# A change to a kernel

A Trainium2 kernel in raw Bass. Each change is traced through the code before it is run; then its result is given, and at the end why.

## The inputs

From the reference program:

~~~python
D_MODEL = 1024
BATCH = 1
SEQ = 128
DEPTH = 1
DEC_BATCH = 1
DEC_SEQ = 128
PAST_LEN = 128
GRID_W = 64
EPS = 1e-6
SSM_WIDTH = D_MODEL // 2
SSM_GROUP = 16
SSM_GROUPS = SSM_WIDTH // SSM_GROUP
SSM_STATE = 64
MLA_HEADS = 8
QK_NOPE = 64
QK_ROPE = 32
V_DIM = 64
Q_RANK = 384
KV_RANK = 256
MLA_WIDTH = MLA_HEADS * V_DIM
MIX_WIDTH = SSM_WIDTH + MLA_WIDTH
IN_WIDTH = SSM_WIDTH + Q_RANK + KV_RANK + QK_ROPE
IN_SPLITS = (SSM_WIDTH, SSM_WIDTH + Q_RANK, SSM_WIDTH + Q_RANK + KV_RANK)
ROPE_BASE = 10000.0
Q_BLOCK = 128
N_KEYS = 128
N_EXPERTS = N_KEYS * N_KEYS
PEER_HEADS = 8
PEER_TOPK = 16
KEY_DIM = 128
TOKEN_BLOCK = 128
kernel_name = "hymba_s5_mla_peer_prefix_dit"
F32 = jnp.float32
~~~

The reference program's inputs, by name, type and shape:

~~~text
x_prompt: float32 [1, 128, 1024]
x_sample: float32 [1, 128, 1024]
c: float32 [1, 1024]
cache_ckv: float32 [1, 1, 128, 256]
cache_krope: float32 [1, 1, 128, 32]
state_ssm: float32 [1, 1, 2, 2, 32, 64]
c_ctx: float32 [1024]
w_mod: float32 [1, 1024, 6144]
b_mod: float32 [1, 6144]
norm1: float32 [1, 1024]
w_in: float32 [1, 1024, 1184]
ssm_lam_re: float32 [1, 2, 32, 64]
ssm_lam_im: float32 [1, 2, 32, 64]
ssm_log_dt: float32 [1, 2, 32]
ssm_b_re: float32 [1, 2, 32, 64, 16]
ssm_b_im: float32 [1, 2, 32, 64, 16]
ssm_c_re: float32 [1, 2, 32, 16, 64]
ssm_c_im: float32 [1, 2, 32, 16, 64]
ssm_d: float32 [1, 512]
w_glu: float32 [1, 512, 512]
q_norm: float32 [1, 384]
w_uq: float32 [1, 384, 768]
kv_norm: float32 [1, 256]
w_uk: float32 [1, 256, 512]
w_uv: float32 [1, 256, 512]
w_out: float32 [1, 1024, 1024]
norm2: float32 [1, 1024]
w_query: float32 [1, 1024, 2048]
sub_keys: float32 [1, 8, 2, 128, 128]
u_table: float32 [1, 16384, 1024]
v_table: float32 [1, 16384, 1024]
final_norm: float32 [1024]
~~~

## The kernel

This version passes the check below. Parts that the changes do not touch are left out, as marked.

~~~python
import math
from contextlib import ExitStack
import numpy as np
import concourse.bass as bass
from concourse import mybir
F32 = mybir.dt.float32
U32 = mybir.dt.uint32
ALU = mybir.AluOpType
ACT = mybir.ActivationFunctionType
AX = mybir.AxisListType
P = 128
G = 2
D = 1024
KD = D // P
EPS = 1e-6
SSM = 512
SG, SN, SP_ = 32, 64, 16
TILES = SG * SN // P
DT = 2 * TILES
NC = SSM // P
STEP = 4
CHUNKS = P // STEP
SL = CHUNKS + 1
POWERS = 10
QR, KVR, ROPE, NOPE, VD = 384, 256, 32, 64, 64
# ... lines 26 to 28 left out
SCALE = QK ** -0.5
PH, TOPK, NKEYS = 8, 16, 128
# ... lines 31 to 38 left out
PAGE = 2048
# ... lines 40 to 43 left out
LOW = -3.0e38
TWO_PI = 6.283185
PAGES = [(f"mod0.{k}", (0, 1, 2, 3, 4, 5, 0, 1)[k]) for k in range(8)]
PAGES += [("in_u.0", 2), ("in_u.1", 3), ("qkv.0", 4), ("qkv.1", 5), ("qkv.2", 0), ("mod1.0", 1), ("uq", 6), ("ukv", 7)]
PAGES += [(f"mod1.{k}", 1 + k % 3) for k in range(1, 8)] + [("glu", 3), ("out0.1", 1), ("out0.0", 2)]
# ... lines 49 to 54 stand in the diff
def row_plan():
    free = [15, 3, 4, 5, 2, 13]
    arriving = {12: 0, 36: 15, 70: 6, 71: 7, 82: 1, 83: 14, 88: 8}
    rows, before, uses, queue = [], [], [], [(p, None) for p in free]
    count = {}
# ... lines 60 to 75 left out
def bank_plan():
# ... lines 77 to 97 left out
    order += [(f"acc_{g}_{h}", 2 * g + h) for g in range(G) for h in range(2)]
    plan, uses = {}, [0] * 8
    for name, bank in order:
        uses[bank] += 1
        plan[name] = (bank, uses[bank])
# ... lines 103 to 110 stand in the diff
    plan = bank_plan()
    ROW, ROW_BEFORE, ROW_USE = row_plan()
    with ExitStack() as ctx:
        def sb(name, shape, dt=F32):
            return ctx.enter_context(nc.sbuf_tensor(name, shape, dt))
        def sem(name):
            return ctx.enter_context(nc.semaphore(name))
        WIN0 = 8 * PAGE
        Y0 = WIN0 + 128 + 4096
# ... lines 120 to 122 left out
        MEM = U0 + 1024
        TOK1 = 15 * PAGE
        mem = sb("mem", [P, MEM])
# ... lines 126 to 131 left out
        modrow = sb("modrow", [P, 3, 512])
        brow = sb("brow", [P, 512])
        scol = sb("scol", [P, KD, 32])
        krope = sb("krope", [P, 3, ROPE])
        cqT1 = sb("cqT1", [P, QR])
        ones0 = sb("ones0", [P, 2 * SL])
# ... lines 138 to 144 stand in the diff
            cut[name] = consts[:, at:at + n]
            at += n
        ccol = cut["ccol"].rearrange("p (k g) -> p k g", k=KD)
# ... lines 148 to 154 stand in the diff
        o = [0]
        def part(n):
            o[0] += n
            return small[:, o[0] - n:o[0]]
        msx, rstd = part(2), part(2)
        ms_a, rstd_a = part(4), part(4)
        ms_2, rstd_2 = part(2), part(2)
# ... lines 162 to 168 stand in the diff
        krt = part(2 * ROPE).rearrange("p (i a d) -> p i a d", i=2, a=1)
        ssum, rsum = part(2), part(2)
        idx = part(PICKS * G).bitcast(U32)
        gate = part(PICKS * G)
        o = [12 * PAGE + DEEP * P]
        def part(n):
            o[0] += n
            return mem[:, o[0] - n:o[0]]
# ... lines 177 to 183 left out
        def page(n):
            return mem[:, PAGE * n:PAGE * n + PAGE]
        o = [6 * PAGE]
        def early(n):
            o[0] += n
            return mem[:, o[0] - n:o[0]]
        bm = early(2 * DT * SP_).rearrange("p (r a q) -> p r a q", r=2, q=SP_)
# ... lines 191 to 197 stand in the diff
        spare = mem[:, Z0:Z0 + 2048].rearrange("p (a k q) -> p a k q", a=DT, k=STEP)
        tabs = mem[:, TAB0:U0].rearrange("p (s a n) -> p s a n", s=2, a=DT)
        ut = mem[:, U0:MEM].rearrange("p (c j n) -> p c j n", c=NC, j=4)
        xpow = late[:, 0:4096].rearrange("p (r a k q) -> p r a k q", r=2, a=DT, k=STEP)
        dec = late[:, 4096:4096 + 2 * WORK // 4].rearrange("p (b a n) -> p b a n", b=2, a=8)
        cm = late[:, 5152:6176].rearrange("p (r a q) -> p r a q", r=2, q=SP_)
        toep = late[:, 5152:6176].rearrange("p (c j n) -> p c j n", c=NC, j=4)
# ... lines 205 to 210 left out
        uT = h[:, 1, :].rearrange("p (g c t) -> p g c t", g=G, c=NC)
        ygh = uT
        kvb, ckv_out = h[:, 0, 0:KVR], h[:, 0, KVR:2 * KVR]
        kern = h[:, 0, 512:512 + NC * 112].rearrange("p (c n) -> p c n", c=NC)
# ... lines 215 to 252 left out
        def row_of(pick):
            return page(ROW[pick])
        filled = [sem(f"bank{b}_filled") for b in range(8)]
        emptied = [sem(f"bank{b}_emptied") for b in range(8)]
# ... lines 257 to 264 stand in the diff
            sem(n) for n in ("silu_ready", "dt_ready", "lrp_ready", "mag_ready", "arg_ready", "sine_ready", "coef_used"))
        angle_ready, tab_ready, xpow_ready, x0_ready, lag0_ready, ypow_ready = (
            sem(n) for n in ("angle_ready", "tab_ready", "xpow_ready", "x0_ready", "lag0_ready", "ypow_ready"))
        sqx_ready, rstdx_ready, xn_ready = sem("sqx_ready"), sem("rstdx_ready"), sem("xn_ready")
        cols_ready = sem("cols_ready")
        sqa_ready, rstda_ready, latent_ready, ckv_ready, krope_ready = (
            sem(n) for n in ("sqa_ready", "rstda_ready", "latent_ready", "ckv_ready", "krope_ready"))
        rad4_ready, dec_ready, bu_ready, bu_used, prod_ready, v_ready, g_ready, qd_ready, qp_ready, last_ready = (
            sem(n) for n in ("rad4_ready", "dec_ready", "bu_ready", "bu_used", "prod_ready", "v_ready", "g_ready",
                             "qd_ready", "qp_ready", "last_ready"))
        sum_ready, out_used, cols2_ready, rootd_ready = (sem(n) for n in ("sum_ready", "out_used", "cols2_ready", "rootd_ready"))
        y_ready, ysb_ready, ysh_ready, y_read, yg_ready, ygh_ready, ssm_ready = (
            sem(n) for n in ("y_ready", "ysb_ready", "ysh_ready", "y_read", "yg_ready", "ygh_ready", "ssm_ready"))
        q_ready, k_ready, nb_ready, exp_ready, rr_ready, probs_ready = (
            sem(n) for n in ("q_ready", "k_ready", "nb_ready", "exp_ready", "rr_ready", "probs_ready"))
        g1_ready, sq2_ready, rstd2_ready, h2_ready, g2_ready = (
            sem(n) for n in ("g1_ready", "sq2_ready", "rstd2_ready", "h2_ready", "g2_ready"))
        scores_ready, best_ready, gexp_ready, idx_ready, gates_ready = (
            sem(n) for n in ("scores_ready", "best_ready", "gexp_ready", "idx_ready", "gates_ready"))
        row_landed = {p: sem(f"row{p}_landed") for p in sorted(set(ROW))}
        dots_ready, gel_ready, wts_ready, diag_ready, row_free, row_added = (
            sem(n) for n in ("dots_ready", "gel_ready", "wts_ready", "diag_ready", "row_free", "row_added"))
        sqf_ready, rstdf_ready, y_out_ready, stored = sem("sqf_ready"), sem("rstdf_ready"), sem("y_out_ready"), sem("stored")
        ckv_stored, ssm_stored = sem("ckv_stored"), sem("ssm_stored")
        block = ctx.enter_context(nc.Block())
        def bank(name):
            return psum[:, plan[name][0], :]
# ... lines 292 to 294 left out
        def wait_emptied(eng, name):
            b, n = plan[name]
            eng.wait_ge(emptied[b], n)
# ... lines 298 to 307 left out
        def chunks(ap, d):
            return ap[:, :, ::-1] if d else ap
# ... lines 310 to 321 left out
        def _(sp):
            def wait_used(name):
                if name in MOD:
                    sp.wait_ge(mod_used, MOD.index(name) + 1)
                else:
                    wait_filled(sp, LAST_USE[name])
            def load(name):
                n, at_ = ORDER[name], page_at(name)
# ... lines 330 to 333 left out
                sp.dma_start(page(at_)[:, 0:src.shape[1]], src).then_inc(landed[at_], 16)
            sp.dma_start(consts[:, :], consts_in).then_inc(consts_here, 16)
            sp.dma_start(powers.rearrange("p a k -> p (a k)"), powers_in).then_inc(powers_in_, 16)
            sp.dma_start(bm.rearrange("p r a q -> p (r a q)"), bmat).then_inc(b_in, 16)
            for k in range(2):
                load(f"mod0.{k}")
            sp.dma_start(x[:, 0, :], x_prompt).then_inc(x_in, 16)
            sp.dma_start(x[:, 1, :], x_sample).then_inc(x_in, 16)
# ... lines 342 to 348 stand in the diff
            load("in_u.0")
            load("in_u.1")
            sp.dma_start(krope[:, 1, :], cache_krope).then_inc(late_in, 16)
            wait_filled(sp, "xT_0_1")
            sp.dma_start(kvb, kv_norm.to_broadcast([P, KVR])).then_inc(kvb_in, 16)
            for name in ("qkv.0", "qkv.1", "qkv.2", "mod1.0"):
                load(name)
            sp.wait_ge(coef_used, 1)
            load("uq")
            sp.dma_start(page(0)[:, 1344:1728], w_uq[:, 1920:2304]).then_inc(uq_tail_in, 16)
            load("ukv")
            for n in range(ORDER["mod1.1"], ORDER["mod2a.0"]):
# ... lines 361 to 372 stand in the diff
            for g, y in enumerate((y_prompt, y_sample)):
                sp.wait_ge(y_out_ready, g + 1)
                sp.dma_start(y, h[:, g, :]).then_inc(stored, 16)
            sp.wait_ge(stored, 2 * 16)
            sp.wait_ge(ckv_stored, 2 * 16)
            sp.wait_ge(ssm_stored, 16)
        @block.tensor
        def _(pe):
            def start(name):
                b, n = plan[name]
                if n > 1:
                    pe.wait_ge(emptied[b], n - 1)
                return psum[:, b, :]
            def finish(ins, name):
                ins.then_inc(filled[plan[name][0]], 1)
# ... lines 388 to 397 stand in the diff
                out = start(name) if k == 0 else bank(name)
                arrived(f"mod{q}.{k}")
                w = weight(f"mod{q}.{k}", 512, 4)
                for j in range(4):
                    mm = pe.matmul(out[32 * j:32 * j + 32, :], scol[:, k, :], w[:, j, :], start=k == 0, stop=k == KD - 1,
                                   tile_position=(0, 32 * j))
                if k < KD - 1:
                    mm.then_inc(mod_used, 1)
                else:
# ... lines 407 to 416 stand in the diff
                for k in range(2):
                    for j in range(2):
                        at_ = 64 * k + 32 * j
                        mm = pe.matmul(out[at_:at_ + 32, :], scol[:, 2 * i + k, :], w[:, 2 * k + j, :],
                                       start=i == 0, stop=i == 3, tile_position=(0, at_))
                if i < 3:
                    mm.then_inc(mod_used, 1)
                else:
# ... lines 425 to 441 stand in the diff
            def transposes(name, sources, rows=P):
                out = start(name)
                for i, src in enumerate(sources):
                    mm = pe.transpose(out[0:rows, P * i:P * i + P], src, ident)
                finish(mm, name)
            def input_weights(c):
                if c == 0:
# ... lines 449 to 459 stand in the diff
                for k in range(KD):
                    arrived(f"in_u.{k // 4}")
# ... lines 462 to 480 stand in the diff
                pe.wait_ge(ypow_ready, 2)
                out = start("K")
                for c in range(NC):
                    for d, at_, lo, hi in ((0, 3, 0, 4), (1, 0, 2, 5), (1, 3, 5, 6)):
                        for r in range(2):
                            for j in range(4):
                                a, o_ = 8 * c + 4 * d + j, 112 * c + SP_ * at_
                                mm = pe.matmul(out[32 * j:32 * j + 32, o_:o_ + SP_ * (hi - lo)], x0[:, a, r, :],
                                               ypow[:, r, a, lo:hi, :].rearrange("p k q -> p (k q)"),
                                               start=c == 0 and d == 0 and r == 0, stop=c == NC - 1 and lo == 5 and r == 1,
                                               tile_position=(0, 32 * j))
                finish(mm, "K")
            def toeplitz(half):
                if half == 0:
# ... lines 495 to 501 stand in the diff
                wait_emptied(pe, f"W_{u}_1")
                wait_emptied(pe, f"Us_{u}")
# ... lines 504 to 527 stand in the diff
                for j in range(4):
                    for d in range(2):
                        a = 4 * d + j
                        for r in range(2):
                            for e in range(2):
                                es = slice(64 * e, 64 * e + 64)
                                mm = pe.matmul(out[es, 64 * j:64 * j + 64], ypow[es, r, 8 * u + a, 1:5, :].rearrange("p k q -> p (k q)"),
# ... lines 535 to 648 left out
            def columns_turned():
                wait_emptied(pe, "mq1")
# ... lines 651 to 703 left out
            def first_scores(half):
                wait_emptied(pe, f"qry_0_0{'ab'[half]}")
# ... lines 706 to 722 left out
            pe.wait_ge(consts_here, 16)
# ... lines 724 to 732 left out
            wait_emptied(pe, "mq0")
# ... lines 734 to 758 left out
            pe.wait_ge(bu_used, NC)
# ... lines 760 to 778 left out
            y_spread(2)
            quad_step(1, 7)
            y_local(3)
            y_carried(3)
# ... lines 783 to 795 stand in the diff
            wait_emptied(pe, "at0")
            out_projection(0, 0, range(4, 8), first=True)
            out_projection(0, 1, range(4, 8), first=True)
            pair_step("a", 2)
# ... lines 800 to 808 left out
            pe.wait_ge(y_read, NC)
# ... lines 810 to 823 left out
            for pick in range(PICKS * G):
# ... lines 825 to 881 left out
                elif pick in (104, 105, 106, 107):
                    if pick == 104:
                        wait_emptied(pe, "mq2b")
# ... lines 885 to 888 left out
        def _(act):
            n = [0]
            def step(ins):
                n[0] += 1
                ins.then_inc(act_step, 1)
                act.wait_ge(act_step, n[0])
            def evacuate(dst, src, name):
                wait_filled(act, name)
                empties(act.copy(dst, src), name)
# ... lines 898 to 901 left out
            def hT_from(g, q):
                wait_filled(act, f"xT_{g}_{q}")
                act.wait_ge(cols_ready, 1)
                for i in range(4):
                    k = 4 * q + i
                    ins = act.activation(hT[:, k, P * g:P * g + P], bank(f"xT_{g}_{q}")[:, P * i:P * i + P], ACT.Identity,
                                         bias=bcol[:, g, k:k + 1], scale=acol[:, g, k:k + 1])
                    if i == 3:
# ... lines 910 to 916 stand in the diff
                evacuate(ut[:, c, :, :], bank(f"Us_{c}")[:, 0:256].rearrange("p (j n) -> p j n", j=4), f"Us_{c}")
            def latent_squares(g):
                for i, (name, width) in enumerate(((f"cq_{g}", QR), (f"kv_{g}", KVR))):
                    wait_filled(act, name)
                    act.activation(att[g].cqn[:, 0:width] if i == 0 else att[g].ckvn[:, g, :], bank(name)[:, 0:width], ACT.Square,
                                   accum_out=ms_a[:, 2 * g + i:2 * g + i + 1]).then_inc(sqa_ready, 1)
                act.copy(krope[:, 2 * g, :], bank(f"cq_{g}")[:, QR:QR + ROPE]).then_inc(krope_ready, 1)
# ... lines 924 to 958 left out
            def key_ropes(g):
                a = att[g]
                if g:
                    act.wait_ge(krope_ready, 3)
                    act.wait_ge(late_in, 16)
                for b in range(a.blocks):
                    act.copy(a.ktok[:, b, :, NOPE:QK], krope[:, a.b0 + b:a.b0 + b + 1, :].to_broadcast([P, HEADS, ROPE])).then_inc(k_ready, 1)
# ... lines 966 to 972 left out
            def attention_exp(g):
# ... lines 974 to 976 left out
                for i in range(HEADS):
                    q = i // a.per
                    ins = act.activation(a.probs[:, w * i:w * i + w], bank(f"s_{g}_{q}")[:, w * (i % a.per):w * (i % a.per) + w], ACT.Exp,
                                         bias=nb[:, i:i + 1], scale=SCALE, accum_out=rs[:, i:i + 1])
# ... lines 981 to 994 left out
            def y_evac(u):
                act.wait_ge(y_ready, u + 1)
                act.copy(ysb[:, u % 2, :, :], psum[:, 4 + u % 2, 0:256].rearrange("p (j n) -> p j n", j=4)).then_inc(ysb_ready, 1)
            def spread_evac(v, g, half, dst, signal):
                evacuate(dst[:, 512 * half:512 * half + 512], bank(f"row_{v}_{g}_{half}"), f"row_{v}_{g}_{half}")
                wait_emptied(act, f"row_{v}_{g}_{half}")
                act.sem_inc(signal, 1)
            def root_spread(g):
                act.wait_ge(rstd2_ready, g + 1)
                act.activation(root_diag[g], ident, ACT.Copy, scale=rstd_2[:, g:g + 1]).then_inc(rootd_ready, 1)
            def normed_evac(g, q):
                wait_filled(act, f"h2T_{g}_{q}")
                act.wait_ge(cols2_ready, 1)
                for i in range(4):
                    k = 4 * q + i
                    ins = act.activation(hT[:, k, P * g:P * g + P], bank(f"h2T_{g}_{q}")[:, P * i:P * i + P], ACT.Identity,
                                         bias=bcol[:, g, k:k + 1], scale=acol[:, g, k:k + 1])
# ... lines 1012 to 1037 left out
            def weigh(pick):
# ... lines 1039 to 1052 left out
                act.activation(diag[:, slot, :], ident, ACT.Copy, scale=wts[:, cut_]).then_inc(diag_ready, 1)
            act.wait_ge(consts_here, 16)
# ... lines 1055 to 1062 left out
            act.activation(cang, cang, ACT.Sin, scale=-TWO_PI, bias=half_pi[:, :]).then_inc(sine_ready, 1)
            act.wait_ge(x_in, 32)
# ... lines 1065 to 1074 left out
            act.wait_ge(c_in, 16)
# ... lines 1076 to 1081 left out
            act.activation(tabs[:, 0, :, :], tabs[:, 0, :, :], ACT.Sin, scale=-TWO_PI, bias=half_pi[:, :]).then_inc(tab_ready, 1)
# ... lines 1083 to 1224 left out
        def _(pool):
            n = [0]
            def step(ins):
                n[0] += 1
                ins.then_inc(pool_step, 1)
                pool.wait_ge(pool_step, n[0])
            pool.memset(brow[:, :], 0.0).then_inc(pool_set, 1)
            pool.wait_ge(pool_set, 1)
            step(pool.memset(half_pi[:, :], math.pi / 2.0))
            step(pool.memset(half_neg[:, :], -0.5))
            pool.memset(scol[:, :, :], 0.0).then_inc(pool_set, 1)
# ... lines 1236 to 1241 stand in the diff
            def inverse_root(out, src, width, sem_, count, signal):
                pool.wait_ge(sem_, count)
                for lo, hi, w in width:
                    step(pool.tensor_scalar(src[:, lo:hi], src[:, lo:hi], 1.0 / w, EPS, ALU.mult, ALU.add))
                pool.tensor_tensor(out, src, half_neg[:, 0:src.shape[1]], ALU.pow).then_inc(signal, 1)
            inverse_root(rstd, msx, [(0, 2, D)], sqx_ready, 2, rstdx_ready)
            pool.wait_ge(mag_ready, 1)
            for u in range(2):
                pool.tensor_tensor(dec[:, u, :, :], ones0[:, :].unsqueeze(1).to_broadcast([P, 8, 2 * SL]),
                                   rad4[:, 8 * u:8 * u + 8].unsqueeze(2).to_broadcast([P, 8, 2 * SL]), ALU.mult).then_inc(rad4_ready, 1)
# ... lines 1252 to 1254 left out
            for e in range(2):
                es = slice(64 * e, 64 * e + 64)
# ... lines 1257 to 1277 left out
            def s5_turns(u):
                for r, (k, tab) in enumerate(((1, 1), (3, 0))):
                    pool.wait_ge(qd_ready, 2 * u + r + 1)
                    pool.tensor_tensor(view(u, k), view(u, k), table(u, tab, 0, SL), ALU.mult).then_inc(qp_ready, 1)
                for r in range(2):
                    pool.wait_ge(qp_ready, 2 * u + 2)
                    pool.tensor_tensor(view(u, r), view(u, r), view(u, 2 + r), ALU.add).then_inc(sum_ready, 1)
# ... lines 1285 to 1289 left out
            def available(page_, pick):
                if page_ == 15:
                    if pick == 0:
                        pool.wait_ge(mod_used, MOD.index("mod2b.2") + 1)
                    else:
                        wait_filled(pool, "at1")
                elif page_ == 3:
                    pool.wait_ge(mod_used, MOD.index("mod2b.3") + 1)
                elif page_ in (4, 5):
                    wait_filled(pool, "kv_1")
                elif page_ in (2, 13):
                    pool.wait_ge(out_used, 1 + (2, 13).index(page_))
# ... lines 1302 to 1342 left out
        def _(dve):
            n = [0]
            def step(ins):
                n[0] += 1
                ins.then_inc(dve_step, 1)
                dve.wait_ge(dve_step, n[0])
            def tt(out, a, b, op):
                step(dve.tensor_tensor(out, a, b, op))
            def by_power(v):
                return v.unsqueeze(2).to_broadcast([P, DT, POWERS])
            dve.wait_ge(consts_here, 16)
            dve.wait_ge(dt_ready, 1)
            tt(lr, lre, dtv, ALU.mult)
            dve.wait_ge(powers_in_, 16)
# ... lines 1357 to 1399 left out
            dve.wait_ge(b_in, 16)
            for r, op in ((0, ALU.subtract), (1, ALU.add)):
                tt(xpow[:, r, :, :, :], mat(bm, r), coef(cre), ALU.mult)
                tt(spare, mat(bm, 1 - r), coef(cim), ALU.mult)
                ins = dve.tensor_tensor(xpow[:, r, :, :, :], xpow[:, r, :, :, :], spare, op)
# ... lines 1405 to 1414 left out
            for half in range(2):
                ks = slice(4 * half, 4 * half + 4)
# ... lines 1417 to 1430 left out
            dve.wait_ge(c_in, 16)
# ... lines 1432 to 1442 left out
            def s5_products(u):
# ... lines 1444 to 1446 left out
                for k, (r, tab, d_) in enumerate(((0, 0, 0), (1, 1, 0), (1, 0, 0), (0, 1, 0))):
                    dve.tensor_tensor(view(u, k)[:, :, :, 1:SL], psum[:, r, :].rearrange("p (a g n) -> p a g n", a=8, g=G),
                                      table(u, tab, 1, SL), ALU.mult).then_inc(prod_ready, 1)
                dve.wait_ge(prod_ready, 4 * u + 4)
                dve.sem_inc(bu_used, 1)
            def s5_scans(u):
# ... lines 1453 to 1456 left out
                for r in range(2):
                    dve.wait_ge(v_ready, 2 * u + r + 1)
                    dve.tensor_tensor_scan(work[u][:, 2 * r + 1, :], dec[:, u % 2, :, :].rearrange("p a n -> p (a n)"),
                                           work[u][:, 2 * r, :], 0.0, ALU.mult, ALU.add).then_inc(g_ready, 1)
            def s5_turns(u):
                dve.wait_ge(g_ready, 2 * u + 2)
                dve.tensor_tensor(view(u, 0), view(u, 1), table(u, 0, 0, SL), ALU.mult).then_inc(qd_ready, 1)
                for g in range(G):
                    ins = dve.scalar_tensor_tensor(view(u, 2)[:, :, g, :], view(u, 3)[:, :, g, :], -1.0, tabs[:, 1, 8 * u:8 * u + 8, :],
                                                   ALU.mult, ALU.mult)
                ins.then_inc(qd_ready, 1)
            def skip(c):
                dve.wait_ge(ysh_ready, c + 1)
                dve.scalar_tensor_tensor(yT[:, c, :, :], uT[:, :, c, :], dcol[:, c:c + 1],
                                         psum[:, 4 + c % 2, 256:512].rearrange("p (g t) -> p g t", g=G),
                                         ALU.mult, ALU.add).then_inc(y_read, 1)
            def gated(g):
                dve.wait_ge(ygh_ready, 1)
                wait_emptied(dve, f"glu{g}")
                dve.scalar_tensor_tensor(ygh[:, 1, :, :] if g else mixT[:, 0:4, 0:P], th, 1.0, ygh[:, g, :, :],
                                         ALU.add, ALU.mult).then_inc(ssm_ready, 1)
# ... lines 1478 to 1487 left out
            def probs_scaled(g):
# ... lines 1489 to 1491 left out
                dve.tensor_tensor(pv, pv, rr.unsqueeze(2).to_broadcast([P, HEADS, a.blocks * P]), ALU.mult).then_inc(probs_ready, 1)
            def residual(g, half):
# ... lines 1494 to 1498 left out
                tt(x[:, g, cut_], x[:, g, cut_], tmpB[g][:, cut_], ALU.add)
            def norm_columns():
                wait_filled(dve, "mcs")
                wait_filled(dve, "mcc")
                sh = bank("mcs").rearrange("p (q j c) -> p c q j", q=4, j=4)
# ... lines 1504 to 1513 stand in the diff
            def normed_first():
                wait_filled(dve, "h2T_0_0")
                for k in range(4):
                    ins = dve.tensor_scalar(hT[:, k, 0:P], bank("h2T_0_0")[:, P * k:P * k + P], acol[:, 0, k:k + 1], bcol[:, 0, k:k + 1],
                                            ALU.mult, ALU.add)
                    if k == 3:
                        empties(ins, "h2T_0_0")
            def square_sum(g):
                dve.tensor_tensor_reduce(out=tmpB[g], in0=x[:, g, :], in1=x[:, g, :], scale=1.0, scalar=0.0,
                                         op0=ALU.mult, op1=ALU.add, accum_out=ms_2[:, g:g + 1]).then_inc(sq2_ready, 1)
                dve.wait_ge(sq2_ready, g + 1)
            def rotary(dst, src, tmp, heads, tail):
# ... lines 1526 to 1528 left out
                for r in range(2):
                    for s_ in range(2):
                        at_, of = 16 * r + 8 * s_, 16 * r + 8 * (1 - s_)
# ... lines 1532 to 1539 left out
            def tables_searched(u, heads=(0, 2)):
                dve.wait_ge(scores_ready, heads[1] if u == 0 else SCORED.index(u) + 1)
# ... lines 1542 to 1555 left out
            def pairs_second(u, heads=(0, 2)):
                lo, hi = heads
                top8([cand2[:, a, :] for a in range(hi - lo)], cand2, best[:, lo:hi], pos[:, lo:hi], 8)
                ins = dve.tensor_tensor(gates(u)[:, lo:hi], best[:, lo:hi], best[:, lo:hi, 0:1].to_broadcast([P, hi - lo, TOPK]),
# ... lines 1560 to 1578 left out
            def number(u, heads=(0, 2), ranks=(0, TOPK)):
# ... lines 1580 to 1583 left out
                for a in range(lo, hi):
                    at_ = pos[:, a, first_:end]
# ... lines 1586 to 1613 left out
            def add_row(pick):
# ... lines 1615 to 1620 left out
                else:
                    dve.wait_ge(row_added, rank - 1)
                    ins = dve.scalar_tensor_tensor(side, row, weight_, side, ALU.mult, ALU.add)
                ins.then_inc(row_added, 1)
            def add_experts(g):
# ... lines 1626 to 1638 left out
                dve.tensor_tensor_reduce(out=out2, in0=x[:, g, :], in1=x[:, g, :], scale=1.0, scalar=0.0,
                                         op0=ALU.mult, op1=ALU.add, accum_out=ms_f[:, g:g + 1]).then_inc(sqf_ready, 1)
# ... lines 1641 to 1731 left out
    half = ROPE // 2
    inv = (1.0 / (np.float32(base) ** (np.arange(0, half, 2, dtype=np.float32) / np.float32(half)))).astype(np.float32)
    row = (np.arange(tokens) // grid).astype(np.float32)[:, None] * inv
# ... lines 1735 to 1746 left out
    return np.ascontiguousarray(np.stack([np.zeros_like(a), a], axis=-1)).reshape(P, -1)
def by_state(a):
    a = np.asarray(a).reshape(2, NC, 4, 2, SN, SP_)
    return np.ascontiguousarray(a.transpose(3, 4, 1, 0, 2, 5)).reshape(P, DT * SP_)
def lag_powers():
    out = np.zeros((NC, 2, 4, POWERS), np.float32)
    out[:, 0, :, 0:4], out[:, 1, :, 0:4] = (3, 2, 1, 0), (0, 1, 2, 3)
# ... lines 1754 to 1764 stand in the diff
    w = np.asarray(w).reshape(KD, P, 12, 512)
    first = w[:, :, 0:8].reshape(KD, P, 2, 2048).transpose(2, 0, 1, 3)
    last = w[:, :, 8:12].reshape(4, 2, P, 2, 2, 512).transpose(3, 0, 2, 1, 4, 5).reshape(2, 4, P, 2048)
    return first, last
def by_partition(w, cols):
    w = np.asarray(w)
    rows, n = w.shape
    return w.reshape(rows // P, P, n // cols, cols).transpose(2, 1, 0, 3).reshape(n // cols, P, rows // P * cols)
def kernel(**inputs):
# ... lines 1774 to 1778 left out
    w_mod01, w_mod2 = modulation_steps(a["w_mod"][0])
    columns = {
        "ccol": np.stack([a["c_ctx"], a["c"][0]], axis=1).reshape(KD, P, G).transpose(1, 0, 2).reshape(P, KD * G),
        "lam": np.concatenate([by_unit(v) for v in (a["ssm_lam_re"][0], a["ssm_lam_im"][0], ldt)], axis=1),
        "h0": with_zeros(by_unit(a["state_ssm"][0, 0].transpose(1, 0, 2, 3))),
        "dcol": a["ssm_d"][0].reshape(NC, P).T, "n1col": a["norm1"][0].reshape(KD, P).T,
# ... lines 1785 to 1797 stand in the diff
        "bmat": np.concatenate([by_state(a[k][0]) for k in ("ssm_b_re", "ssm_b_im")], axis=1),
        "cmat": np.concatenate([by_state(a[k][0].transpose(0, 1, 3, 2)) for k in ("ssm_c_re", "ssm_c_im")], axis=1),
        "w_glu": by_partition(a["w_glu"][0], SSM)[0],
        "w_uq": by_partition(a["w_uq"][0], 384).transpose(1, 0, 2).reshape(P, 6 * 384), "kv_norm": a["kv_norm"],
        "w_ukv": by_partition(np.concatenate([a["w_uk"][0], a["w_uv"][0]], axis=0), 512)[0],
# ... lines 1803 to 1817 left out
~~~

## The check

Each version is built for the chip and then run in the instruction-level simulator with its race detector on. The run must end, and the outputs must be finite and agree with the reference within bounds. A version can fail by a data race, a semaphore race, a deadlock, NaN or inf, wrong values, a read of memory that it has not written, or a refusal by the build. The simulator fills memory that was never written with NaN and refuses most reads of bytes that still belong to an earlier tile. The race detector takes semaphore waits and drains, with what follows from them, as order. Queue order serves between TensorE's matmuls and transposes, except in the row-tile case below; on another engine it does not order a compute instruction's write after an earlier compute instruction's read, whatever the distance. It also counts as data races, when nothing orders them, two engines on one PSUM bank and 32-partition quadrant, reads included; two matmuls from different row tiles of one tiling mode into one bank and quadrant; and two Pool instructions in which different Q7 cores both read or both write the same 16 partitions, the cores being counted from each operand's start partition. A wait on an engine's compute instruction covers its earlier compute instructions. Most reads of SBUF or PSUM bytes last written under another tensor's name are refused, padding included.

## Change 1, to the kernel above

~~~diff
--- before.py
+++ after.py
@@ -49,6 +49,7 @@
 PAGES += [("mod2a.0", 15), ("mod2a.1", 8), ("out1.1", 14), ("out1.0", 13), ("mod2a.2", 9), ("mod2a.3", 15), ("query0.0", 8), ("query0.1", 9)]
 PAGES += [(f"mod2b.{i}", (15, 3)[i % 2]) for i in range(4)]
 PAGES += [("query1.0", 6), ("query1.1", 7), ("query2.0", 1), ("query2.1", 14), ("query3.0", 8), ("query3.1", 9)]
+FIRST_QUERY = "query1.0"
 ORDER = {name: n for n, (name, _) in enumerate(PAGES)}
 SCORED = [0, 0, 1, 2, 4, 5, 3, 6, 7]
 FOUND = [2, 4, 6, 7, 8, 9, 10, 11]
@@ -103,8 +104,8 @@
     return plan
 VEC = {"sh1": 0, "sc1": 1, "g1": 2, "sh2": 3, "sc2": 4, "g2": 5}
 CONSTS = [("ccol", KD * G), ("lam", 3 * DT), ("h0", 4 * DT), ("dcol", NC), ("n1col", KD), ("n2col", KD), ("qncol", 3), ("kvcol", 2),
-          ("iota", TOPK), ("chunk", SL), ("ident", P), ("phase", P), ("pad", 8 * 48), ("rope", 2 * ROPE)]
-def layer(nc, x_prompt, x_sample, consts_in, powers_in, w_mod01, w_mod2, b_mod, w_in_u, w_in_qkv, bmat, cmat,
+          ("iota", TOPK), ("chunk", SL), ("ident", P), ("phase", P), ("b2col", 2 * KD), ("rope", 2 * ROPE)]
+def layer(nc, x_prompt, x_sample, consts_in, powers_in, w_mod01, w_mod2, b_mod, spots_in, w_in_u, w_in_qkv, bmat, cmat,
           w_glu, w_uq, kv_norm, w_ukv, w_out, w_query, keys, uv_table,
           final_norm, cache_ckv, cache_krope,
           y_prompt, y_sample, new_ckv, new_krope, new_ssm):
@@ -138,7 +139,7 @@
         half_neg = sb("half_neg", [P, 4])
         half_pi = sb("half_pi", [P, 1])
         consts = sb("consts", [P, sum(n for _, n in CONSTS)])
-        small = sb("small", [P, 804])
+        small = sb("small", [P, 808])
         psum = ctx.enter_context(nc.psum_tensor("psum", [P, 8, 512], F32))
         cut, at = {}, 0
         for name, n in CONSTS:
@@ -148,7 +149,8 @@
         lam_sb, dcol, n1col, n2col, qncol, kvcol = (cut[k] for k in ("lam", "dcol", "n1col", "n2col", "qncol", "kvcol"))
         h0_sb = cut["h0"].rearrange("p (r a g) -> p r a g", r=2, g=G)
         iota, chunk_no, ident = cut["iota"], cut["chunk"], cut["ident"]
-        pad = cut["pad"].rearrange("p (b n) -> p b n", b=8)
+        b2col = cut["b2col"].rearrange("p (v k) -> p v k", v=2)
+        spots = modrow[:, 1:3, :].rearrange("p a n -> p (a n)")[:, 0:4 * 176].rearrange("p (b n) -> p b n", b=4)
         phase = cut["phase"].rearrange("p (t m) -> p t m", t=STEP)
         rope = cut["rope"].rearrange("p (a d) -> p a d", a=2)
         lre, lim, ldt = lam_sb[:, 0:DT], lam_sb[:, DT:2 * DT], lam_sb[:, 2 * DT:3 * DT]
@@ -162,7 +164,7 @@
         ms_f, rstd_f = part(2), part(2)
         rad4 = part(DT)
         hlast = part(2 * DT)
-        pair_sel = part(4)
+        pair_sel, g1_sel = part(4), part(4)
         acol, bcol = part(G * KD).rearrange("p (g k) -> p g k", g=G), part(G * KD).rearrange("p (g k) -> p g k", g=G)
         mx, nb, rs, rr = part(8), part(8), part(8), part(8)
         dots, gel, wts = part(DEEP), part(DEEP), part(DEEP)
@@ -191,7 +193,7 @@
         powers, sang, cang, mag = (early(DT * POWERS).rearrange("p (a k) -> p a k", k=POWERS) for _ in range(4))
         dtv, turns, kturn, lr, t0, t1, rden, fre, fim, am1 = (early(DT) for _ in range(10))
         cre, cim, ct = (early(DT * STEP).rearrange("p (a k) -> p a k", k=STEP) for _ in range(3))
-        win = mem[:, WIN0 + 128:Y0].rearrange("p (c r a n) -> p c r a n", c=NC, r=2, a=8)
+        win = mem[:, WIN0 + 128:Y0].rearrange("p (c r b n) -> p c r b n", c=NC, r=2, b=4)
         ypow = mem[:, Y0:Z0].rearrange("p (r a k q) -> p r a k q", r=2, a=DT, k=6)
         WORK = 4 * 8 * 2 * SL
         work = [mem[:, at_:at_ + WORK].rearrange("p (k n) -> p k n", k=4) for at_ in (Z0, Z0 + WORK, WIN0, WIN0 + WORK)]
@@ -257,8 +259,9 @@
         landed = {p: sem(f"page{p}_landed") for p in (0, 1, 2, 3, 4, 5, 6, 7, 8, 9, 13, 14, 15)}
         uq_tail_in = sem("uq_tail_in")
         mod_used = sem("mod_used")
-        consts_here, powers_in_, x_in, b_in, c_in, brow_in, late_in = (
-            sem(n) for n in ("consts_here", "powers_here", "x_in", "b_in", "c_in", "brow_in", "late_in"))
+        consts_here, powers_in_, x_in, b_in, c_in, brow_in, late_in, spots_here, g1_bias_in, g2_bias_in = (
+            sem(n) for n in ("consts_here", "powers_here", "x_in", "b_in", "c_in", "brow_in", "late_in", "spots_here",
+                             "g1_bias_in", "g2_bias_in"))
         kvb_in, keys_in, fn_in, cache_in = (sem(n) for n in ("kvb_in", "keys_in", "fn_in", "cache_in"))
         act_step, dve_step, pool_step, pool_set = sem("act_step"), sem("dve_step"), sem("pool_step"), sem("pool_set")
         silu_ready, dt_ready, lrp_ready, mag_ready, arg_ready, sine_ready, coef_used = (
@@ -342,7 +345,8 @@
             for k in range(2, 6):
                 load(f"mod0.{k}")
             sp.wait_ge(pool_set, 1)
-            sp.dma_start(brow[0:12, :], b_mod).then_inc(brow_in, 16)
+            sp.dma_start(brow[0:4, :], b_mod[0:4]).then_inc(brow_in, 16)
+            sp.dma_start(spots.rearrange("p b n -> p (b n)"), spots_in).then_inc(spots_here, 16)
             load("mod0.6")
             load("mod0.7")
             sp.dma_start(cm.rearrange("p r a q -> p (r a q)"), cmat).then_inc(c_in, 16)
@@ -361,12 +365,19 @@
                 load(PAGES[n][0])
             sp.wait_ge(y_ready, NC)
             sp.wait_ge(last_ready, 2 * NC)
+            wait_emptied(sp, "mq1")
+            for j in range(2):
+                sp.dma_start(modrow[32 * j + 2:32 * j + 3, 1, :], b_mod[4 + j:5 + j]).then_inc(g1_bias_in, 16)
             for n in range(ORDER["mod2a.0"], ORDER["mod2b.0"]):
                 load(PAGES[n][0])
             sp.dma_start(page(10), keys).then_inc(keys_in, 16)
             wait_filled(sp, "at0")
             sp.dma_start(att[1].ckvn[:, 0, :], cache_ckv).then_inc(cache_in, 16)
             for n in range(ORDER["mod2b.0"], len(PAGES)):
+                if PAGES[n][0] == FIRST_QUERY:
+                    wait_emptied(sp, "mq2b")
+                    for j in range(2):
+                        sp.dma_start(brow[32 * j + 2:32 * j + 3, :], b_mod[10 + j:11 + j]).then_inc(g2_bias_in, 16)
                 load(PAGES[n][0])
             sp.wait_ge(best_ready, FOUND[3])
             sp.dma_start(fnb, final_norm.to_broadcast([P, D])).then_inc(fn_in, 16)
@@ -388,10 +399,10 @@
             def arrived(name):
                 at_ = page_at(name)
                 pe.wait_ge(landed[at_], 16 * sum(where == at_ for _, where in PAGES[:ORDER[name] + 1]))
-            def bias(q, js):
+            def bias():
                 pe.wait_ge(brow_in, 16)
-                for j in js:
-                    pe.matmul(bank(f"mq{q}")[32 * j:32 * j + 32, :], ident[:, 4 * q + j:4 * q + j + 1].to_broadcast([P, 32]), brow[:, :],
+                for j in range(4):
+                    pe.matmul(bank("mq0")[32 * j:32 * j + 32, :], ident[:, j:j + 1].to_broadcast([P, 32]), brow[:, :],
                               start=False, stop=False, tile_position=(0, 32 * j))
             def quad_step(q, k):
                 name = f"mq{q}"
@@ -407,10 +418,10 @@
                     finish(mm, name)
                     wait_filled(pe, name)
                     pe.sem_inc(mod_used, 1)
-                if k == (KD - 3, 0)[q]:
-                    bias(q, range(4))
+                if q == 0 and k == KD - 3:
+                    bias()
             def pair_step(s, i):
-                name, j0 = f"mq2{s}", 2 * "ab".index(s)
+                name = f"mq2{s}"
                 out = start(name) if i == 0 else bank(name)
                 arrived(f"mod2{s}.{i}")
                 w = weight(f"mod2{s}.{i}", 512, 4)
@@ -425,17 +436,15 @@
                     finish(mm, name)
                     wait_filled(pe, name)
                     pe.sem_inc(mod_used, 1)
-                if i == 0:
-                    for j in range(2):
-                        pe.matmul(out[32 * j:32 * j + 32, :], ident[:, 8 + j0 + j:9 + j0 + j].to_broadcast([P, 32]), brow[:, :],
-                                  start=False, stop=False, tile_position=(0, 32 * j))
             def spread_row(v, g, half):
                 n = 2 * VEC[v] + half
-                name, j = f"row_{v}_{g}_{half}", 32 * (n % 4)
-                if v in ("sc2", "g2"):
-                    column = pair_sel[:, 2 * half + g:2 * half + g + 1]
+                name, at_ = f"row_{v}_{g}_{half}", 2 * half + g
+                if v == "g2":
+                    pe.wait_ge(g2_bias_in, 2 * 16)
+                    column = pair_sel[:, at_:at_ + 1]
                 else:
-                    column = ident[:, j + g:j + g + 1]
+                    pe.wait_ge(g1_bias_in, 2 * 16)
+                    column = g1_sel[:, at_:at_ + 1]
                 out = start(name)
                 mm = pe.matmul(out, column.to_broadcast([P, P]), brow[:, :] if v == "g2" else modrow[:, n // 4, :], start=True, stop=True)
                 finish(mm, name)
@@ -449,11 +458,9 @@
                     pe.wait_ge(xpow_ready, 1)
                 for r in range(2):
                     out = start(f"W_{c}_{r}")
-                    for a in range(8):
-                        for e in range(2):
-                            es = slice(64 * e, 64 * e + 64)
-                            mm = pe.matmul(out[es, 64 * a:64 * a + 64], xpow[es, r, 8 * c + a, :, :].rearrange("p k q -> p (k q)"),
-                                           ident[es, es], start=True, stop=True, tile_position=(64 * e, 64 * e))
+                    for b in range(4):
+                        a = 8 * c + 2 * b
+                        mm = pe.transpose(out[:, P * b:P * b + P], xpow[:, r, a:a + 2, :, :].rearrange("p a k q -> p (a k q)"), ident)
                     finish(mm, f"W_{c}_{r}")
             def input_projection(c):
                 out = start(f"u_{c}")
@@ -462,19 +469,18 @@
                     mm = pe.matmul(out[:, 0:256], weight(f"in_u.{k // 4}", 512, 4)[:, k % 4, P * c:P * c + P], hT[:, k, :],
                                    start=k == 0, stop=k == KD - 1)
                 finish(mm, f"u_{c}")
-            def shifted(out, c, moving):
-                for j in range(4):
-                    for low in range(2):
-                        for e in range(2):
-                            for high in range(2):
-                                q = 64 * e + 32 * high
-                                mm = pe.matmul(out[q:q + 32, 64 * j:64 * j + 64], pad[:, 2 * j + e, 16 - 16 * low:48 - 16 * low],
-                                               moving(2 * high + low), start=low == 0, stop=low == 1, tile_position=(0, q))
+            def shifted(out, moving):
+                for b in range(4):
+                    for t in range(STEP):
+                        mm = pe.matmul(out[:, 64 * b:64 * b + 64], spots[:, b, 48 - 16 * t:176 - 16 * t], moving(t),
+                                       start=t == 0, stop=t == STEP - 1)
                 return mm
             def input_chunked(c):
                 wait_emptied(pe, f"u_{c}")
                 out = start(f"Us_{c}")
-                finish(shifted(out, c, lambda s: uT[:, :, c, s::STEP]), f"Us_{c}")
+                if c == 0:
+                    pe.wait_ge(spots_here, 16)
+                finish(shifted(out, lambda t: uT[:, :, c, t::STEP]), f"Us_{c}")
             def kernels():
                 pe.wait_ge(x0_ready, 1)
                 pe.wait_ge(lag0_ready, 2)
@@ -495,7 +501,7 @@
                     wait_emptied(pe, "K")
                 out = start(f"m_{half}")
                 for c in range(2 * half, 2 * half + 2):
-                    mm = shifted(out[:, 256 * (c % 2):256 * (c % 2) + 256], c, lambda s: kern[:, c, 16 * (3 - s):16 * (3 - s) + 64])
+                    mm = shifted(out[:, 256 * (c % 2):256 * (c % 2) + 256], lambda t: kern[:, c, 16 * (3 - t):16 * (3 - t) + 64])
                 finish(mm, f"m_{half}")
             def s5_in(u):
                 wait_emptied(pe, f"W_{u}_0")
@@ -504,24 +510,24 @@
                 if u:
                     pe.wait_ge(bu_used, u)
                 for r in range(2):
-                    for a in range(8):
-                        d, j = a // 4, a % 4
-                        for e in range(2):
-                            es = slice(64 * e, 64 * e + 64)
-                            mm = pe.matmul(psum[es, r, 64 * a:64 * a + 64], win[es, u, r, a, :],
-                                           chunks(ut[es, u, j, :].rearrange("p (g n) -> p g n", g=G), d),
-                                           start=True, stop=True, tile_position=(64 * e, 64 * e))
+                    for b in range(4):
+                        d, j2 = b // 2, b % 2
+                        for hf, e in ((0, 0), (1, 1), (0, 1), (1, 0)):
+                            hs, es, at_ = slice(64 * hf, 64 * hf + 64), slice(64 * e, 64 * e + 64), 64 * (2 * b + hf)
+                            mm = pe.matmul(psum[es, r, at_:at_ + 64], win[hs, u, r, b, es],
+                                           chunks(ut[hs, u, 2 * j2 + e, :].rearrange("p (g n) -> p g n", g=G), d),
+                                           start=True, stop=True, tile_position=(64 * hf, 64 * e))
                 mm.then_inc(bu_ready, 1)
             def y_local(u):
                 wait_emptied(pe, f"m_{u // 2}")
                 if u >= 2:
                     pe.wait_ge(y_read, u - 1)
                 out = psum[:, 4 + u % 2, :]
-                for j in range(4):
-                    for e in range(2):
-                        es = slice(64 * e, 64 * e + 64)
-                        pe.matmul(out[es, 64 * j:64 * j + 64], toep[es, u, j, :], ut[es, u, j, :], start=j == 0, stop=False,
-                                  tile_position=(64 * e, 64 * e))
+                for j2 in range(2):
+                    for hf, e in ((0, 0), (1, 1), (0, 1), (1, 0)):
+                        hs, es, j = slice(64 * hf, 64 * hf + 64), slice(64 * e, 64 * e + 64), 2 * j2 + hf
+                        pe.matmul(out[es, 64 * j:64 * j + 64], toep[hs, u, 2 * j2 + e, :], ut[hs, u, 2 * j2 + e, :],
+                                  start=j2 == 0 and hf == e, stop=False, tile_position=(64 * hf, 64 * e))
             def y_carried(u):
                 pe.wait_ge(sum_ready, 2 * u + 2)
                 out = psum[:, 4 + u % 2, :]
@@ -783,13 +789,12 @@
             attention_scores(0, 0)
             attention_scores(0, 1)
             y_spread(3)
-            wait_emptied(pe, "mq1")
-            for half in range(2):
-                spread_row("g1", 0, half)
             pair_step("a", 0)
             pair_step("a", 1)
             probs_turned(0, 0)
             probs_turned(0, 1)
+            for half in range(2):
+                spread_row("g1", 0, half)
             pe.wait_ge(yg_ready, 1)
             gate_projection(0, (0, 1, 2, 3))
             attended(0)
@@ -910,7 +915,7 @@
                         empties(ins, f"xT_{g}_{q}")
             def weights_evac(c):
                 for r in range(2):
-                    evacuate(win[:, c, r, :, :], bank(f"W_{c}_{r}").rearrange("p (a n) -> p a n", a=8), f"W_{c}_{r}")
+                    evacuate(win[:, c, r, :, :], bank(f"W_{c}_{r}").rearrange("p (b n) -> p b n", b=4), f"W_{c}_{r}")
             def input_evac(c):
                 evacuate(uT[:, :, c, :], bank(f"u_{c}")[:, 0:256].rearrange("p (g t) -> p g t", g=G), f"u_{c}")
             def chunked_evac(c):
@@ -1236,6 +1241,10 @@
             pool.wait_ge(consts_here, 16)
             step(pool.tensor_tensor(pair_sel.rearrange("p (j g) -> p j g", j=2), ident[:, 0:64].rearrange("p (j c) -> p j c", j=2)[:, :, 0:G],
                                     ident[:, 64:128].rearrange("p (j c) -> p j c", j=2)[:, :, 0:G], ALU.add))
+            step(pool.tensor_tensor(pair_sel.rearrange("p (j g) -> p j g", j=2), pair_sel.rearrange("p (j g) -> p j g", j=2),
+                                    ident[:, 0:64].rearrange("p (j c) -> p j c", j=2)[:, :, G:G + 1].to_broadcast([P, 2, G]), ALU.add))
+            step(pool.tensor_tensor(g1_sel.rearrange("p (j g) -> p j g", j=2), ident[:, 0:64].rearrange("p (j c) -> p j c", j=2)[:, :, 0:G],
+                                    ident[:, 0:64].rearrange("p (j c) -> p j c", j=2)[:, :, G:G + 1].to_broadcast([P, 2, G]), ALU.add))
             step(pool.memset(ones0[:, :], 1.0))
             step(pool.memset(ones0[:, 0:SL + 1:SL], 0.0))
             step(pool.memset(yb[:, :], 0.0))
@@ -1504,10 +1513,10 @@
                 sc = bank("mcc").rearrange("p (q j c) -> p c q j", q=4, j=4)
                 for half in range(2):
                     ks = slice(4 * half, 4 * half + 4)
-                    step(dve.tensor_copy(bcol[:, :, ks], sc[:, 0:G, :, 2 + half]))
+                    tt(bcol[:, :, ks], sc[:, 0:G, :, 2 + half], b2col[:, 1:2, ks].to_broadcast([P, G, 4]), ALU.add)
                     step(dve.scalar_tensor_tensor(acol[:, :, ks], sc[:, 0:G, :, half], 1.0, bcol[:, :, ks], ALU.add, ALU.add))
                     tt(acol[:, :, ks], acol[:, :, ks], n2col[:, ks].unsqueeze(1).to_broadcast([P, G, 4]), ALU.mult)
-                    step(dve.tensor_copy(bcol[:, :, ks], sh[:, 0:G, :, 2 + half]))
+                    tt(bcol[:, :, ks], sh[:, 0:G, :, 2 + half], b2col[:, 0:1, ks].to_broadcast([P, G, 4]), ALU.add)
                 dve.sem_inc(cols2_ready, 1)
                 dve.sem_inc(emptied[plan["mcs"][0]], 1)
                 dve.sem_inc(emptied[plan["mcc"][0]], 1)
@@ -1754,11 +1763,13 @@
     out[:, 0, :, 4:8], out[:, 1, :, 4:8] = (1, 2, 3, 4), (4, 3, 2, 1)
     out[:, :, :, 8], out[:, :, :, 9] = 1, 4
     return np.tile(out.reshape(1, DT * POWERS), (P, 1))
-def padded_identity():
-    out = np.zeros((P, 8, 48), np.float32)
-    for b in range(8):
-        out[16 * b:16 * b + 16, b, 16:32] = np.eye(16, dtype=np.float32)
-    return out.reshape(P, 8 * 48)
+def row_spots():
+    out = np.zeros((2, 2, 2, SP_, 4, 176), np.float32)
+    for j2 in range(2):
+        for hf in range(2):
+            for e in range(2):
+                out[j2, hf, e, :, 2 * j2 + e, 48 + 64 * hf:64 + 64 * hf] = np.eye(SP_, dtype=np.float32)
+    return out.reshape(P, 4 * 176)
 def by_phase():
     return np.eye(P, dtype=np.float32).reshape(P, 2, STEP, SP_).transpose(0, 2, 1, 3).reshape(P, P)
 def modulation_steps(w):
@@ -1785,13 +1796,13 @@
         "n2col": a["norm2"][0].reshape(KD, P).T,
         "qncol": a["q_norm"][0].reshape(3, P).T, "kvcol": a["kv_norm"][0].reshape(2, P).T,
         "iota": np.tile(np.arange(TOPK, dtype=np.float32), (P, 1)), "ident": np.eye(P, dtype=np.float32),
-        "chunk": np.tile(np.arange(SL, dtype=np.float32) * STEP, (P, 1)), "pad": padded_identity(), "phase": by_phase(),
+        "chunk": np.tile(np.arange(SL, dtype=np.float32) * STEP, (P, 1)), "b2col": np.asarray(a["b_mod"][0])[3 * D:5 * D].reshape(2, KD, P).transpose(2, 0, 1).reshape(P, 2 * KD), "phase": by_phase(),
         "rope": rope_tables().reshape(P, 2 * ROPE),
     }
     arrays = {
         "x_prompt": a["x_prompt"][0], "x_sample": a["x_sample"][0],
         "consts_in": np.concatenate([columns[k] for k, _ in CONSTS], axis=1),
-        "powers_in": lag_powers(), "w_mod01": w_mod01, "w_mod2": w_mod2, "b_mod": a["b_mod"][0].reshape(12, 512),
+        "powers_in": lag_powers(), "w_mod01": w_mod01, "w_mod2": w_mod2, "b_mod": a["b_mod"][0].reshape(12, 512), "spots_in": row_spots(),
         "w_in_u": by_partition(w_in[:, 0:SSM], SSM)[0],
         "w_in_qkv": by_partition(np.concatenate([w_in[:, SSM:SSM + QR], w_in[:, SSM + QR + KVR:], w_in[:, SSM + QR:SSM + QR + KVR]],
                                                 axis=1), QKV)[0],
~~~

### Trace

1. Hunks in order.
- `FIRST_QUERY` names the page "query1.0".
- `CONSTS` swaps `pad` (384 columns) for `b2col` (16). `layer` gains `spots_in`, and `small` grows 804 to 808.
- `spots` is a view of `modrow[:, 1:3, :]`, 704 of its 1024 columns.
- `g1_sel` is four more columns of `small`.
- `win` is reshaped to (c, r, b=4, n).
- New semaphores: `spots_here`, `g1_bias_in`, `g2_bias_in`.
- SP: `brow` receives 4 rows, the spots load is added, and bias rows go to `modrow` and `brow` at partitions 2 and 34.
- PE: bias only for mq0. `spread_row` uses selectors. `input_weights` uses full transposes. `shifted` has K=128 and M=128. `s5_in` and `y_local` use row tiles 64*hf and column tiles 64*e. The g1 spread moves later.
- ACT: `weights_evac` view. Pool: two selector sums. DVE: b2col adds.
- Host: `row_spots` and `b2col`.

2. Do the constants fit? `consts` drops 384 columns and gains 16, and `small` gains 4, so space shrinks. `b2col` is `b_mod[3D:5D]` reshaped (2, KD, P) and moved to P by 16, so v=0 is sh2 and v=1 is sc2. In `norm_columns`, `b2col[:, 1:2, ks]` joins `sc`, and `0:1` joins `sh`. `acol` takes sc + 1 + bias. These values are right, and `consts_here` is awaited at the start of the DVE stream.

3. Do the other biases survive? mq0 holds rows 0..3 (sh1, sc1), and `brow[0:4]` with `ident[:, j:j+1]` supplies them. g1 is n = 4, 5, so it lies in `modrow[:, 1, :]` at partitions 0..1 and 32..33. The bias goes to partitions 2 and 34 (`32 * j + 2`), from `b_mod[4 + j]`. `g1_sel` for half j and group g is ident column 32j+g plus column 32j+2, which selects both. g2 is n = 10, 11; `pair_sel` takes 32j+g, 64+32j+g and 32j+2, and `brow` gets `b_mod[10 + j]`. The values agree.

4. Does `spots` collide with the mq1 result in `modrow`? The spots are read by `input_chunked` and by `toeplitz`. mq1 can be evacuated only once `quad_step(1, 7)` finishes, which is printed between `y_spread(2)` and `y_local(3)`. `y_local(2)` and `y_local(3)` need `m_1`, and `y_spread(2)` shows that unit 2 came before. A wait on filled mq1 therefore covers the earlier PE reads. The evacuation line itself is left out. The later bias DMA has `wait_emptied(sp, "mq1")` in front of it, and `spread_row` waits `g1_bias_in` for 32. Both close.

5. Can SP deadlock? `wait_emptied(sp, "mq1")` precedes the mod2a loads, while `quad_step(1, 7)` is issued before `pair_step("a", 0)`, so mq1 does not need those pages. `wait_emptied(sp, "mq2b")` stands before query1.0, after all mod2b loads have been issued, so mq2b has its pages. No cycle is visible.

6. Pool sums: `pair_sel` is read and written in place through `step`, which waits after each instruction. Every operand starts at partition 0, so each core stays on its own 16 partitions. This closes by `pool.wait_ge(pool_step, n[0])`.

7. Transposed weights: `xpow[:, r, a:a+2]` is 2 x 4 x 16 = 128 contiguous columns with a = 8c+2b. The output is 128 x 128 at P*b, and four of them fill 512 columns. Output partitions are (hf, k, q) and output columns are (e, state). `win` holds 4*2*4*128 = 4096 columns, as before. Only one row tile (the whole array) is used, so queue order serves.

8. `shifted`: the stationary is `spots[:, b, 48-16t:176-16t]`, width 128. For t=0 the range is 48..176 and for t=3 it is 0..128, both inside 176. The identity at 48+64*hf lands at output partition 64*hf+16*t. Rows are (j2, hf, e, q), with block b = 2*j2+e. So `ut[hs, c, 2*j2+e]` holds unit j = 2*j2+hf, half e. There is again a single row tile. `spots_here` is awaited at c == 0. This is right in value.

9. `s5_in`, values first. For b=0: d=0, j2=0. `win[hs, u, r, b, es]` has K = (k, q) of direction-unit a = 2b+hf, and M = states of half e. The moving operand is `ut[hs, u, 2*j2+e]`, and the output column is 64*(2b+hf). This matches the old `64 * a` placement with a = 2b+hf. The arithmetic is correct.

10. `s5_in`, order. Old code: `tile_position=(64 * e, 64 * e)` with output `es`. Row tile 0 wrote only partitions 0..63 and row tile 64 only 64..127, so no quadrant of bank r saw both. New code runs (hf, e) = (0,0), (1,1), (0,1), (1,0). For u=0, r=0, b=0 in bank 0:
- (0,0): row tile 0, partitions 0..63, columns 0..63.
- (1,1): row tile 64, partitions 64..127, columns 64..127.
- (0,1): row tile 0, partitions 64..127, columns 0..63.
- (1,0): row tile 64, partitions 0..63, columns 64..127.

Is the third ordered after the second? Both are 64-row tiles of one mode, write bank 0 quadrants 2 and 3, and come from row tiles 64 and 0. No `wait_ge` stands inside these loops; the only increment is `mm.then_inc(bu_ready, 1)` after the last. The stated check excepts row tiles from queue order. The Trainium skill's PSUM page says that different row tiles may not access one bank at the same time, that software must synchronise them, and that such writes raise a collision. Disjoint columns do not help, since conflicts go by bank and quadrant. The fourth against the first has the same fault in quadrants 0 and 1, though the first has one more instruction between. The suspicion stands. A middle trip (r=0, b=2, columns 256..383) and the last (r=1, b=3, bank 1) repeat it.

11. `y_local`: for u=0, bank 4, j2=0, the pairs come in the same order. (1,1) writes partitions 64..127 from row tile 64, then (0,1) writes partitions 64..127 from row tile 0. No wait lies between, so the fault is repeated. The `start=j2 == 0 and hf == e` flags touch separate halves first: (0,0) clears quadrants 0 and 1, and (1,1) clears 2 and 3. If executed in order the values would be right, but the order across row tiles is what is missing.

12. Anything earlier that stops the build? Operand starts are 0 or 64, the tile positions match the start partitions (row from `hs`, column from `es`), and output widths are 64 or 128. No refusal is seen. Where `columns_turned` reads `modrow` lies in left-out lines and is not judged.

13. Weighing: the values, the selectors and the SP waits hold up. The row-tile conflict in `s5_in` depends on no unseen line, and it occurs on every trip as the check counts it; `y_local` would follow. The forecast is a data race: a PSUM bank conflict between matmuls of row tiles 0 and 64 in bank 0, quadrants 2 and 3, at u=0.

Verdict before the run: it fails with a data race (chance of passing: 5 in 100).

### Result

The version failed with a data race.

~~~text
PsumBankConflict: PSUM bank conflict (core 0): PE WRITE(psum) and the earlier PE WRITE(psum) both use PSUM bank 0, partitions 64-95, and nothing orders them: the earlier instruction is PE instruction #114 and engine PE is only synchronized with PE instructions through #104. PSUM collision: two Tensor Engine matmuls from different row tiles (stationary operands at SBUF partitions 64 and 0, tiling mode 64x64) write the same PSUM bank quadrant (partitions 64-127 and 64-127) without ordering. The PE array runs different row tiles of one tiling mode concurrently; on trn2 this is NRT error 1004 (PSUM_COLLISION) at 4 or more fp32 columns per matmul and silently wrong sums at 1-2 columns.
Prior Instruction I-332 :  PE Matmult out=[dt.float32@psum_set+262208:[[4096, 64], [1, 64]]] in=[dt.float32@mem_set+2216320:[[34112, 64], [1, 64]], dt.float32@mem_set+2199744:[[34112, 64], [1, 64]]] start_tensor_calc=True stop_tensor_calc=True tile_size=(64, 64) tile_position=(64, 64) 
Current Instruction I-333 :  PE Matmult out=[dt.float32@psum_set+262144:[[4096, 64], [1, 64]]] in=[dt.float32@mem_set+33152:[[34112, 64], [1, 64]], dt.float32@mem_set+16576:[[34112, 64], [1, 64]]] start_tensor_calc=True stop_tensor_calc=True tile_size=(64, 64) tile_position=(0, 64) 
~~~

## Trying a fix

Steps 10 and 11 already found this. Prior I-332 (PE #114, `tile_position=(64, 64)`) and current I-333 (`tile_position=(0, 64)`) are the second and third `s5_in` matmuls; both write bank 0, partitions 64-127, while PE is synchronized only through #104. `y_local` repeats the slip, before `y_carried` too.

~~~diff
--- before.py
+++ after.py
@@ -265,4 +265,5 @@
         kvb_in, keys_in, fn_in, cache_in = (sem(n) for n in ("kvb_in", "keys_in", "fn_in", "cache_in"))
         act_step, dve_step, pool_step, pool_set = sem("act_step"), sem("dve_step"), sem("pool_step"), sem("pool_set")
+        tile_step = sem("tile_step")
         silu_ready, dt_ready, lrp_ready, mag_ready, arg_ready, sine_ready, coef_used = (
             sem(n) for n in ("silu_ready", "dt_ready", "lrp_ready", "mag_ready", "arg_ready", "sine_ready", "coef_used"))
@@ -504,4 +505,9 @@
                     mm = shifted(out[:, 256 * (c % 2):256 * (c % 2) + 256], lambda t: kern[:, c, 16 * (3 - t):16 * (3 - t) + 64])
                 finish(mm, f"m_{half}")
+            tile_steps = [0]
+            def tiles_settled(ins):
+                tile_steps[0] += 1
+                ins.then_inc(tile_step, 1)
+                pe.wait_ge(tile_step, tile_steps[0])
             def s5_in(u):
                 wait_emptied(pe, f"W_{u}_0")
@@ -510,12 +516,15 @@
                 if u:
                     pe.wait_ge(bu_used, u)
-                for r in range(2):
+                for swap in range(2):
                     for b in range(4):
                         d, j2 = b // 2, b % 2
                         for hf, e in ((0, 0), (1, 1), (0, 1), (1, 0)):
+                            r = (hf + swap) % 2
                             hs, es, at_ = slice(64 * hf, 64 * hf + 64), slice(64 * e, 64 * e + 64), 64 * (2 * b + hf)
                             mm = pe.matmul(psum[es, r, at_:at_ + 64], win[hs, u, r, b, es],
                                            chunks(ut[hs, u, 2 * j2 + e, :].rearrange("p (g n) -> p g n", g=G), d),
                                            start=True, stop=True, tile_position=(64 * hf, 64 * e))
+                    if swap == 0:
+                        tiles_settled(mm)
                 mm.then_inc(bu_ready, 1)
             def y_local(u):
@@ -524,9 +533,13 @@
                     pe.wait_ge(y_read, u - 1)
                 out = psum[:, 4 + u % 2, :]
-                for j2 in range(2):
-                    for hf, e in ((0, 0), (1, 1), (0, 1), (1, 0)):
-                        hs, es, j = slice(64 * hf, 64 * hf + 64), slice(64 * e, 64 * e + 64), 2 * j2 + hf
-                        pe.matmul(out[es, 64 * j:64 * j + 64], toep[hs, u, 2 * j2 + e, :], ut[hs, u, 2 * j2 + e, :],
-                                  start=j2 == 0 and hf == e, stop=False, tile_position=(64 * hf, 64 * e))
+                for crossed in (1, 0):
+                    for j2 in range(2):
+                        for e in range(2):
+                            hf = (e + crossed) % 2
+                            hs, es, j = slice(64 * hf, 64 * hf + 64), slice(64 * e, 64 * e + 64), 2 * j2 + hf
+                            mm = pe.matmul(out[es, 64 * j:64 * j + 64], toep[hs, u, 2 * j2 + e, :], ut[hs, u, 2 * j2 + e, :],
+                                           start=crossed == 1 and j2 == 0, stop=False, tile_position=(64 * hf, 64 * e))
+                    if crossed:
+                        tiles_settled(mm)
             def y_carried(u):
                 pe.wait_ge(sum_ready, 2 * u + 2)
~~~

In `s5_in` the two row tiles use opposite banks, and a completion wait precedes the exchange. `y_local` runs its crossed tiles first, waits, then runs the straight ones, whose row tile per partition half matches that of `y_carried`; `start` clears each half once, on the first crossed tile. One semaphore is added, and its waits count only earlier matmuls. The risk is a fault elsewhere that this one hid, such as the unprinted reads of `modrow`. Chance of passing: 82 in 100.

The patched version passed the check.

The run confirms that the patched version, not run on a chip, passes with both repairs together. The patch cures the fault: `s5_in` gives the row tiles opposite banks, and `y_local` leaves the straight tiles for last. Each function gains one wait per call, so PE gives up the overlap across that point. No part of the change is taken back. The `y_local` hunk was not tested alone, and no further place shows in the printed lines.

## Why change 1 failed

The deciding rule comes from the stated check and the Trainium skill's PSUM page: different row tiles of one tiling mode must not write one bank and quadrant unordered, disjoint columns notwithstanding. Before the change each 64-partition half of the output was written from its own row tile alone. The fault is one that a chip has too: the skill page gives error 1004 at 4 or more fp32 columns per matmul, and these write 64. That was not run.

The trace in hindsight. Step 10 decided it. One detail in it is false: "the first has one more instruction between". Between the first and fourth matmuls stand two, (1,1) and (0,1), against none between the second and third.

Step 11's `y_local` fault is real by the same rule, but the first run stopped before it. The step did not follow it into `y_carried`, whose `es` operands and outputs would meet the crossed tiles in the same way. Step 12's starts and widths hold only for the repacked matmuls: the bias matmuls in the same diff start at `32 * j` and are 512 columns wide. The outcome does not turn on that.

Steps 4 and 5 rest partly on left-out lines (the mq1 evacuation, the start of the PE order). The patched version keeps the spots in `modrow`, the late bias rows, the selectors, the moved g1 spread and the SP waits, so those doubts close for the simulator. It also keeps the paired transposes of step 7 and the layout of steps 8 and 9, so the passing run covers them too.

To carry over. When small matmuls are repacked so that the row tile no longer follows the output's partitions, list for each PSUM bank and quadrant the row tiles that write it; two of one tiling mode with no wait or explicit drain between them conflict, even on disjoint columns.
